# A change to a kernel

A Trainium2 kernel in raw Bass. Each change is traced through the code before it is run; then its result is given, and at the end why.

## The inputs

From the reference program:

~~~python
D_MODEL = 1024
BATCH = 1
SEQ = 1024
DEPTH = 1
CHUNK = 64
D_MIX = D_MODEL
HEAD_DIM = 64
D_A = D_MIX // 2
D_B = D_MIX - D_A
N_HEADS_A = D_A // HEAD_DIM
N_HEADS_B = D_B // HEAD_DIM
N_IDX_HEADS = 16
IDX_DIM = 64
TOPK_MAX = 256
ROPE_THETA = 500000.0
ROT_DIM = HEAD_DIM // 4
IDX_ROT_DIM = IDX_DIM // 4
RET_THETA = 10000.0
Q_BLOCK = 128
N_GROUPS = 4
EXPERTS_PER_GROUP = 8
N_EXPERTS = N_GROUPS * EXPERTS_PER_GROUP
TOP_K_FINE = 2
D_EXPERT = D_MODEL // 2
MOE_BLOCK = 128
EPS = 1e-6
SPLITS = (D_A, D_A, D_A, N_IDX_HEADS * IDX_DIM, IDX_DIM, N_IDX_HEADS, D_B, D_B, D_B, D_B)
D_IN = sum(SPLITS)
kernel_name = 'hybrid_dsa_retention_hmoe_block'
_drawn_inputs = setup_inputs
def setup_inputs(seed: int = 0) -> dict:
    key = jax.random.key(seed)
    ks = jax.random.split(key, 16)
    nrm = jax.random.normal
    D = D_MODEL
    x = nrm(ks[0], (BATCH, SEQ, D), jnp.float32)
    c = nrm(ks[1], (BATCH, D), jnp.float32)
    offs = jax.random.randint(ks[2], (BATCH, 1), 0, 4096)
    positions = (offs + jnp.arange(SEQ)[None, :]).astype(jnp.int32)
    w_ada = nrm(ks[3], (DEPTH, D, 6 * D), jnp.float32) * (0.5 * D ** -0.5)
    b_ada = 0.01 * nrm(ks[4], (DEPTH, 6 * D), jnp.float32)
    g_norm_mix = 1.0 + 0.01 * nrm(ks[5], (DEPTH, D), jnp.float32)
    w_in = nrm(ks[6], (DEPTH, D, D_IN), jnp.float32) * D ** -0.5
    w_o = nrm(ks[7], (DEPTH, D_MIX, D), jnp.float32) * D_MIX ** -0.5
    g_norm_ffn = 1.0 + 0.01 * nrm(ks[8], (DEPTH, D), jnp.float32)
    w_router_group = nrm(ks[9], (DEPTH, D, N_GROUPS), jnp.float32) * D ** -0.5
    w_router_expert = nrm(ks[10], (DEPTH, N_GROUPS, D, EXPERTS_PER_GROUP), jnp.float32) * D ** -0.5
    w_up = nrm(ks[11], (DEPTH, N_EXPERTS, D, D_EXPERT), jnp.float32) * D ** -0.5
    w_gate = nrm(ks[12], (DEPTH, N_EXPERTS, D, D_EXPERT), jnp.float32) * D ** -0.5
    w_down = nrm(ks[13], (DEPTH, N_EXPERTS, D_EXPERT, D), jnp.float32) * D_EXPERT ** -0.5
    g_norm_final = 1.0 + 0.01 * nrm(ks[14], (D,), jnp.float32)
    return {'x': x, 'c': c, 'positions': positions, 'w_ada': w_ada, 'b_ada': b_ada,
            'g_norm_mix': g_norm_mix, 'w_in': w_in, 'w_o': w_o, 'g_norm_ffn': g_norm_ffn,
            'w_router_group': w_router_group, 'w_router_expert': w_router_expert,
            'w_up': w_up, 'w_gate': w_gate, 'w_down': w_down, 'g_norm_final': g_norm_final}
def setup_inputs(seed=0):
    import zlib
    import numpy as np
    out = dict(_drawn_inputs(seed))
    spreads = {}
    factors = {'g_norm_mix': 3.696, 'g_norm_ffn': 3.459, 'g_norm_final': 5.791}
    for name, (base, spread) in spreads.items():
        noise = np.random.default_rng([zlib.crc32(name.encode()), seed]).standard_normal(out[name].shape)
        drawn = base * np.exp(spread * noise) if base else spread * noise
        out[name] = jnp.asarray(drawn.astype(out[name].dtype))
    for name, factor in factors.items():
        out[name] = (out[name] * factor).astype(out[name].dtype)
    return out
~~~

## The kernel

This version passes the check below. Parts that the changes do not touch are left out, as marked.

~~~python
from contextlib import ExitStack
import numpy as np
import concourse.bass as bass
from concourse import mybir
F32 = mybir.dt.float32
F32R = mybir.dt.float32r
I32 = mybir.dt.int32
I8 = mybir.dt.int8
I16 = mybir.dt.int16
BF16 = mybir.dt.bfloat16
ALU = mybir.AluOpType
ACT = mybir.ActivationFunctionType
X_AXIS = mybir.AxisListType.X
P = 128
D = 1024
S = 1024
T = S // P
KD = D // P
HD = 64
HA, HB = 8, 8
# ... lines 21 to 29 left out
MAX_ITEMS = 2 * S // P + NE
# ... lines 31 to 38 left out
TILES = (0, 1, 2, 3, 4, 5, 6, 7)
WO_ORDER = (4, 5, 6, 7, 0, 1, 2, 3)
SMALLEST = 2.0 ** -126
ROUND = 12582912.0
NO_TOKEN = 4096
TWO_PI = 2.0 * np.pi
PI_HI = 6.28125
PI_MID = float(np.float32(np.round((TWO_PI - PI_HI) * 2**20) / 2**20))
PI_LO = float(np.float32(TWO_PI - PI_HI - PI_MID))
PI_IN = 3.1415925
KEYS_AT, KEYS = 2560, 80
CHUNKS = (("qi0", 1536, 512), ("qi1", 2048, 512), ("qb", 2640, 512), ("kb", 3152, 512),
          ("vb", 3664, 512), ("gb", 4176, 512), ("qa", 0, 512), ("ka", 512, 512), ("va", 1024, 512))
INDEX, RETAIN, ATTEND = 0, 2, 6
FIRST_SCORED = TOPK // P
SCORED = range(FIRST_SCORED, T)
ACC_OFF = {i: sum(P * (j + 1) for j in SCORED if j < i) for i in SCORED}
ACC_ALL = sum(P * (j + 1) for j in SCORED)
SELECT = ((7, 4, 3), (6, 5, 2))
SELECT_STEPS = 32 * len(SELECT)
def constant_table():
    p = np.arange(P)
    parts = {}
    parts["ident"] = np.eye(P)
    parts["before"] = (p[:, None] < p[None, :])
    parts["causal"] = (p[None, :] >= p[:, None])
    inv_a = np.float32(500000.0) ** (-np.arange(8, dtype=np.float32) / np.float32(8))
    inv_b = np.float32(10000.0) ** (-np.arange(32, dtype=np.float32) / np.float32(32))
    parts["invf"] = np.tile(np.concatenate([inv_a, inv_b])[None], (P, 1))
    lg = np.log1p(-np.exp2(-5.0 - np.arange(HB)))
    parts["kfac"] = np.exp(-(p[:, None] + 1.0) * lg[None]) * HD ** -0.5
    parts["xi"] = np.exp((p[:, None] + 1.0) * lg[None])
    parts["carry"] = np.tile(np.repeat(np.exp(P * lg), HD)[None], (P, 1))
    parts["unseen"] = np.tile(np.where(p < HD, 1.0, 0.0)[:, None], (1, HD))
    parts["desc"] = np.tile(np.arange(8, 0, -1)[None], (P, 1))
    parts["iota"] = np.tile(np.arange(P)[None], (P, 1))
    parts["even"] = np.tile(2 * np.arange(MAX_ITEMS // 2)[None], (P, 1))
    parts["need"] = np.tile([[511.0 - P * (i + 1) for g in SELECT for i in g]], (P, 1))
    parts["token"] = p[:, None] + P * np.arange(T)[None] - NO_TOKEN
    at, off = {}, 0
    for name, a in parts.items():
        at[name] = (off, off + a.shape[1])
        off += a.shape[1]
    return np.ascontiguousarray(np.concatenate([np.asarray(a, np.float32) for a in parts.values()], 1)), at
CONST, CONST_AT = constant_table()
class Own:
    def __init__(self, engine, step):
        self.engine, self.step, self.count = engine, step, {}
        self.last = None
    def go(self, instruction, sem=None):
        sem = sem or self.step
        instruction.then_inc(sem, 1)
        self.count[sem.name] = self.count.get(sem.name, 0) + 1
        self.last = (sem, self.count[sem.name])
    def wait(self):
        self.engine.wait_ge(*self.last)
    def __call__(self, instruction, sem=None):
        self.go(instruction, sem)
        self.wait()
def block_kernel(nc, x, ccol, pos, w_ada, b_cols, b_gt1, b_sc2, b_sh2, b_gt2, g_cols, g_ffn, g_final, w_in, w_o, w_router,
                 w_up, w_gate, w_down, const, out):
    ctx = ExitStack()
    with ctx:
        def sb(name, shape, dt=F32):
            return ctx.enter_context(nc.sbuf_tensor(name, shape, dt))
# ... lines 104 to 107 left out
        q_dram = nc.dram_tensor("q_dram", (P, 4, S), F32).ap()
        k_dram = nc.dram_tensor("k_dram", (P, 4, S), F32).ap()
        b_dram = nc.dram_tensor("b_dram", (4, S, DMIX), F32).ap()
        yb_dram = nc.dram_tensor("yb_dram", (S, DMIX), F32).ap()
        x1_dram = nc.dram_tensor("x1_dram", (S, D), F32).ap()
        xn_dram = nc.dram_tensor("xn_dram", (S, D), F32).ap()
        y_dram = nc.dram_tensor("y_dram", (MAX_ITEMS * P, D), F32).ap()
        before = ExitStack()
# ... lines 116 to 159 left out
        WK = sb("WK", [P, 10000])
        ada_late = WK[:, 5904:10000].rearrange("p (a k c) -> p a k c", a=2, k=2)
        late_sum = [WK[:, a:a + 512] for a in (8704, 9216)]
# ... lines 163 to 177 left out
        L = sb("L", [P, T, 36])
        cosT, sinT, nsinT = tab[:, 0], tab[:, 1], tab[:, 2]
        def work(spec):
            out_, off = {}, 0
            for name, shape in spec:
                n = int(np.prod(shape))
                v = WK[:, off:off + n]
                if len(shape) == 2:
                    v = v.rearrange("p (a b) -> p a b", a=shape[0])
                elif len(shape) == 3:
                    v = v.rearrange("p (a b c) -> p a b c", a=shape[0], b=shape[1])
                out_[name] = v
                off += n
            assert off <= 10000, off
            return out_
        W0 = work([("sq", (D,)), ("mac", (2, D)), ("ang", (T, 40)), ("k", (T, 40)), ("r", (T, 40)), ("c", (T, 40))])
        WA = work([("tmp", (3, 512)), ("s1", (128,)), ("s2", (128,)), ("trq", (2, 512)), ("R", (3, 1024))])
        w_keys = WK[:, 4352:4992].rearrange("p (k c) -> p k c", k=KD)
        keys_turned = WK[:, 0:1024]
        keys = WK[:, 1024:1664].rearrange("p (t c) -> p t c", t=T)
        key_rows = WK[:, 1664:2688].rearrange("p (t c) -> p t c", t=T)
        key_s1, key_s2 = [WK[:, a:a + 128].rearrange("p (t a d) -> p t a d", t=T, a=2) for a in (2688, 4992)]
        W = {}
        x_slot = BIG[:, 16384:20480], BIGR[:, 16384:20480], BIGR[:, 20480:24576]
        y_slot = KV[:, 0:4096], KVR[:, 0:4096], KVR[:, 4096:8192]
        slots = [(WK[:, 5904:10000], WKR[:, 5904:10000], ACCR[:, 0:4096]), y_slot, y_slot, x_slot, y_slot, x_slot, y_slot,
                 x_slot, y_slot]
        W.update({n: [by_k(part) for part in parts] for n, parts in enumerate(slots)})
        EV = [WK[:, 2816 + 512 * n:3328 + 512 * n] for n in range(4)]
# ... lines 207 to 214 stand in the diff
        sel_keep, sel_key, sel_flip, sel_try, sel_low = [WK[:, 9758 + 6 * n:9764 + 6 * n].bitcast(I32) for n in range(5)]
        signs = {i: Wk[:, a:a + P * (i + 1) // 4].bitcast(I8)
                 for i, a in ((7, 0), (4, 256), (3, 416), (6, 544), (5, 768))}
        signs[2] = WK[:, 9788:9884].bitcast(I8)
        sel_eq = Wk[:, 0:512].bitcast(BF16)
        sel_run = Wk[:, 512:1024].bitcast(I16)
        WC = work([("S", (3, 1024)), ("PT", (2, 512)),
                   ("yb", (512,)), ("yT", (8, P)), ("h2T", (8, P)), ("sq", (D,))])
        yhi = WKR[:, 7680:8704].rearrange("p (k n) -> p k n", k=KD)
        ylo = WKR[:, 4608:5632].rearrange("p (k n) -> p k n", k=KD)
        WC["bias01"] = sb("bias01", [P, 256])[:, :]
        WC["wr"] = sb("wr", [P, 8 * 36])[:, :]
        WC["q"] = [v.rearrange("p (s j n) -> p s j n", s=2, j=4) for v in (KV[:, 9216:10240], KV[:, 6144:7168])]
        def queries(i):
            return WC["q"][0 if i < 2 else 1][:, i % 2]
        PT = [WC["PT"][:, 0], WC["PT"][:, 1], KV[:, 5120:5632], KV[:, 5632:6144]]
        WC["gt1"] = KV[:, 8192:9216]
        WC["x"] = KV[:, 4096:5120]
        WC["sc2"] = BIG[:, 4096:5120]
        WC["sh2"] = BIG[:, 5120:6144]
        WC["g"] = BIG[:, 6144:7168]
        WR = work([("e1", (T, NE)), ("e2", (T, NE)), ("A", (T, NE)), ("pre", (T, NE)), ("V", (T, NE)),
                   ("tmp", (T, NE)), ("f", (T, 8)), ("f2", (T, 8)), ("o1", (T, 8)), ("o2", (T, 8)),
                   ("ca", (T, 8)), ("G", (T, NG)), ("cg", (T, NG)), ("m", (T,)), ("gm", (T,)), ("t1", (T,)),
                   ("t2", (T,)), ("e2x", (T,)), ("cnt", (NE,)), ("nb", (NE,)), ("ends", (2, NE)), ("start", (NE,)),
                   ("row", (2, T)), ("q", (2, T)), ("r", (2, T)), ("col", (1,)), ("place", (1,)), ("it", (MAX_ITEMS * NE,)),
                   ("ef", (64,)), ("h", (64,))])
        WR["ohp"] = WK[:, 6312:6312 + 16 * P].rearrange("p (r n) -> p r n", r=16)
        WR["ohi"] = WK[:, 8360:8360 + 16 * 2 * TBL].rearrange("p (r a n) -> p r a n", r=16, a=2)
# ... lines 244 to 247 left out
        WF["x"] = [WK[:, 6312 + D * s:6312 + D * (s + 1)] for s in range(2)] + \
            [WK[:, 1024:2048]] + [KV[:, a:a + D] for a in (4096, 6144, 7168, 8192)] + [BIG[:, 17 * D:18 * D]]
        WF["gf"] = WK[:, 8360:8360 + D]
# ... lines 251 to 260 left out
        PS = ctx.enter_context(nc.psum_tensor("PS", [P, 8, 512], F32))
# ... lines 262 to 268 left out
        G = Signals()
# ... lines 270 to 307 left out
        def tile(t):
            return slice(P * t, P * (t + 1))
# ... lines 310 to 322 left out
        for i in range(T + 1):
# ... lines 324 to 327 left out
            if i < T:
                order.append(("rows", i))
        uses7 = []
        for kind, n in order:
            if kind == "late":
                uses7.append(("late", n, 0))
            if kind == "rows":
                uses7.append(("rows", n, 0))
# ... lines 336 to 356 left out
        PEELED = 3
# ... lines 358 to 371 left out
        def _(sp):
# ... lines 373 to 392 left out
            def load_rows(name, n, t):
                sp.dma_start(WB[name], b_dram[n, tile(t), :]).then_inc(G("ld_bqk" if name in "qk" else f"ld_b{name}"), 16)
            for n in range(RETAIN, ATTEND):
# ... lines 396 to 398 left out
                for t in range(T):
# ... lines 400 to 404 left out
                    sp.dma_start(b_dram[n - RETAIN, tile(t), :], EV[m % 4]).then_inc(G(f"st_ev{m % 4}"), 16)
                    if n == ATTEND - 1 and t == T // 2:
                        for j in range(4):
                            sp.wait_ge(G(f"st_ev{j}"), 16 * 6)
# ... lines 409 to 412 left out
            for j in range(4):
                sp.wait_ge(G(f"st_ev{j}"), 16 * 8)
# ... lines 415 to 417 left out
            def store_retained(t):
                sp.wait_ge(G("b_out"), t + 1)
                sp.dma_start(yb_dram[tile(t), :], WB["y"]).then_inc(G("st_yb"), 16)
# ... lines 421 to 484 left out
            def half(item, i, s, q):
# ... lines 486 to 496 left out
            def step(i, s, last):
                for q in GATE:
                    half(i, i, s, q)
                if not known(i, 1):
                    for q in DOWN:
                        half(i - 1, i, s, q)
                for q in UP:
                    half(i, i, s, q)
# ... lines 505 to 508 left out
            for q in DOWN:
                half(count(rounds) - 1, count(rounds), TAIL, q)
# ... lines 511 to 513 left out
            sp.dma_start(WF["gf"], g_final).then_inc(G("ld_gf"), 16)
            sp.wait_ge(G("m_end"), 1)
            sp.dma_start(WF["x"][T - 1], x1_dram[tile(T - 1), :]).then_inc(G(f"ld_x{T - 1}"), 16)
            for t in range(T):
                sp.wait_ge(G("f_out"), t + 1)
                sp.dma_start(out[tile(t), :], WF["x"][t]).then_inc(G(f"slot{t % NF}"), 16)
            for s in range(NF):
                sp.wait_ge(G(f"slot{s}"), 16 + 16 * (T // NF))
        @block.gpsimd
        def _(pool):
            own = Own(pool, G("pool_step"))
            tt = nc.gpsimd.tensor_tensor
            own.go(nc.gpsimd.memset(expo[:, :], -0.5))
            own(nc.gpsimd.memset(zero[:, :], 0.0), G("pool_set"))
            own(nc.gpsimd.memset(ones[:, :], 1.0), G("pool_set"))
            own(nc.gpsimd.memset(WC["bias01"], 0.0), G("pool_set"))
            pool.wait_ge(G("norm_ms"), 1)
            own(tt(small[:, 8:16], small[:, 0:8], expo[:, :], ALU.pow), G("norm_rs"))
            for n in range(LATE_STEPS):
                group, k = divmod(n, 4)
                pool.wait_ge(*((G("late_used"), n) if n else (G("a_proj"), T)))
                for a in range(2):
                    pool.dma_start(ada_late[:, a], wada_v[:, LATE[2 * group + a][1], 2 * k:2 * k + 2])\
                        .then_inc(G("ld_late"), 16)
            for m in range(2 * T):
                ev = EV[m % 4]
                ev3 = ev.rearrange("p (h d) -> p h d", h=HB)
                pool.wait_ge(G("b_split"), m + 1)
                if m < T:
                    own(tt(ev, ev, SWAPPED[m % 2], ALU.add), G("b_added"))
# ... lines 544 to 552 stand in the diff
            for t in range(T):
                b_root(t)
            for k in range(4, KD):
                pool.wait_ge(G("w_hi"), 4 * (ATTEND + 3) + WO_ORDER.index(k) + 1)
                own.go(tt(wo_lo[:, k], wo[:, k], wo_hi[k].bitcast(F32), ALU.subtract), G("wo_lo"))
            for kind, n in order:
                if kind == "norm":
                    pool.wait_ge(G("norm_ms"), T + n + 2)
                    own(tt(small[:, 49:50], small[:, 48:49], expo[:, 0:1], ALU.pow), G("norm_rs"))
            pool.wait_ge(G("c_ytr"), T)
            pool.wait_ge(G("b7_ready"), len(uses7))
            own(nc.gpsimd.memset(WM["Xg"], 0.0), G("xg_clear"))
            pool.wait_ge(G("r_done"), 1)
            pool.wait_ge(G("st_xn"), 16 * T)
            def take_index(column, s):
                nc.gpsimd.tensor_copy(gidx[:, s:s + 1], column).then_inc(G("m_idx"), 1)
            def gather(s):
                nc.gpsimd.indirect_dma_start(
                    out=WM["Xg"][:, s], out_offset=None, in_=xn_dram,
                    in_offset=bass.IndirectOffsetOnAxis(ap=gidx[:, s:s + 1], axis=0),
                    bounds_check=S - 1, oob_is_err=False).then_inc(G(f"ld_rows{s}"), 16)
            def take_weight(i, s):
                column = tw[:, i:i + 1] if known(i, PEELED + 1) else tw[:, bass.ds(i, 1)]
                nc.gpsimd.tensor_copy(wcol[:, s:s + 1], column).then_inc(G("m_w"), 1)
            for i in range(2):
                take_index(tbl[:, i:i + 1], i)
            pool.wait_ge(G("m_idx"), 2)
            gather(0)
            rounds = nc.gpsimd.value_load(items[0:1, 63:64], min_val=1, max_val=MOST_ROUNDS)
            pool.wait_ge(G("r_done"), 2)
# ... lines 583 to 607 left out
        def _(act):
            own = Own(act, G("act_step"))
            A = nc.scalar.activation
            for t in range(T):
                act.wait_ge(G(f"ld_x{t}"), 16)
                own(A(W0["sq"], xall[:, t, :], ACT.Square, accum_out=small[:, 16 + t:17 + t]), G("norm_sq"))
# ... lines 614 to 616 left out
            own.go(A(flat(sinT), flat(W0["r"]), ACT.Sin))
            own.go(A(flat(nsinT), flat(W0["r"]), ACT.Sin, scale=-1.0))
            own(A(flat(cosT), flat(W0["c"]), ACT.Sin), G("rope_tab"))
            for t in range(T):
                act.wait_ge(G("xt_ready"), t + 1)
                b = 4 + 2 * (t % 2)
                own.go(A(hT[:, :, tile(t)], PS[:, b:b + 2, :].rearrange("p b (k n) -> p (b k) n", k=4), ACT.Copy),
                       G("hT_raw"))
            act.wait_ge(G("pool_set"), 1)
            def zero_rows(n):
                n, h = divmod(n, 2)
                rows = slice(n * MAX_ITEMS // 4 * P, (n + 1) * MAX_ITEMS // 4 * P)
                act.dma_start(y_dram[rows, 512 * h:512 * h + 512].rearrange("(i p) c -> p i c", p=P),
                              zero[:, :].unsqueeze(1).to_broadcast([P, MAX_ITEMS // 4, 512]))\
                    .then_inc(G(f"st_y{h}"), 16)
            def split_high(n, part=None):
                act.wait_ge(G(f"ld_w{n % 3}"), 16 * (n // 3 + 1))
                raw_, _, hi = W[n]
                for k in range(0, KD, 2) if part is None else (2 * part,):
                    own.go(A(hi[:, k:k + 2], raw_[:, k:k + 2], ACT.Copy), G("w_hi"))
            def hidden_high(half):
                part = slice(512 * half, 512 * half + 512)
                for k in range(KD):
                    act.wait_ge(G("hT_ready"), KD * half + k + 1)
                    own.go(A(hT_hi[:, k, part], hT[:, k, part], ACT.Copy), G("hT_hi"))
            def a_copy(u):
# ... lines 643 to 654 left out
                own.go(A(dst, PS[:, bank_of(u), 0:w], ACT.Copy), G("a_copied"))
            hidden_high(0)
            act.wait_ge(G("key_pe"), 1)
            own.go(A(keys_turned[0:KEYS, 0:512], PS[0:KEYS, 6, :], ACT.Copy), G("key_act"))
# ... lines 659 to 661 left out
            own.go(A(keys_turned[0:KEYS, 512:1024], PS[0:KEYS, 7, :], ACT.Copy), G("key_act"))
            act.wait_ge(G("key_pe"), 3)
            own.go(A(keys.rearrange("p (b t) c -> p b t c", b=2),
                     PS[:, 6:8, 0:4 * KEYS].rearrange("p b (t c) -> p b t c", t=4), ACT.Copy), G("key_act"))
            for u in range(TURN1):
                a_copy(u)
                if u == 3:
                    split_high(1)
                if u % 2 == 0:
                    zero_rows(u // 2)
            for u in range(NU):
                K = cols_of(FIRST_SCORED + u // NIH)
                b = 2 * (u % 3)
                act.wait_ge(G("sc_ready"), u + 1)
                if u >= 3:
                    act.wait_ge(G("sc_acc"), u - 2)
                own.go(A(WA["R"][:, u % 3, 0:K], PS[:, b:b + 2, :].rearrange("p b c -> p (b c)")[:, 0:K], ACT.Relu),
                       G("sc_relu"))
                if u >= NU // 2 and u % SPLIT_AT == 0 and u < NU // 2 + 4 * SPLIT_AT:
                    split_high(RETAIN, (u - NU // 2) // SPLIT_AT)
            for group in range(2):
                act.wait_ge(G("late_used"), LATE_STEPS)
                own.go(A(late_sum[group], PS[:, 6 + group, :], ACT.Copy, scale=1.0 / 32), G("late_sum"))
            def count_above(n):
                group = n % 2
                act.wait_ge(G(f"sel_try{group}"), n // 2 + 1)
                for j, i in enumerate(SELECT[group]):
                    K, col = cols_of(i), 3 * group + j
                    own.go(A(signs[i], ACC[:, ACC_OFF[i]:ACC_OFF[i] + K], ACT.Sign,
                             bias=sel_try.bitcast(F32)[:, col:col + 1], accum_out=sel_count[:, col:col + 1]),
                           G(f"sel_counted{group}"))
            counts = iter(range(SELECT_STEPS))
            def count_some(most):
                for n in [n for _, n in zip(range(most), counts)]:
                    count_above(n)
# ... lines 697 to 706 stand in the diff
                n, t = divmod(u, T)
                if n >= RETAIN + 2:
                    m = u - FIRST[RETAIN]
                    act.wait_ge(G("a_proj"), u + 1)
                    if n == RETAIN + 2:
                        act.wait_ge(G("b_added"), 2 * T)
                    act.wait_ge(G(f"st_ev{m % 4}"), 16 * (m // 4))
                    own.go(A(EV[m % 4], PS[:, bank_of(u), :], ACT.Copy if n == RETAIN + 2 else ACT.Silu), G("b_copied"))
                if t == 3:
                    split_high(n + 1)
                count_some(1 + u % 2)
            for step in range(3 * T):
                t, part = divmod(step, 3)
                a_copy(FIRST[ATTEND] + step)
                if part == 0:
                    b_evacuate(t)
                if step == 3:
                    split_high(ATTEND + 1)
                if step == T + 3:
                    split_high(ATTEND + 2)
                count_some(2)
            def exponent(u):
                i, h = divmod(u, HA)
                S_ = WC["S"][:, u % 3, 0:cols_of(TILES[i])]
                act.wait_ge(G("c_soft"), u + 1)
                own.go(A(S_, S_, ACT.Exp, bias=nmax[:, u % 4:u % 4 + 1], scale=-1.0, accum_out=ssum[:, i % 2, h:h + 1]),
                       G("c_exp"))
            def choice_exponents(n):
                some = slice((T - 1) * n, T - 1 + n)
                act.wait_ge(G("r_arg"), n + 1)
                own.go(A(WR["cg"][:, some], WR["cg"][:, some], ACT.Exp))
                own.go(A(WR["e2x"][:, some], WR["e2x"][:, some], ACT.Exp), G("r_exp"))
            for kind, i in order:
                if kind == "choose" and i == 1:
                    choice_exponents(0)
                if kind == "heads":
# ... lines 743 to 748 left out
                    for g in range(groups(i)):
                        for h in range(lo, hi):
# ... lines 751 to 755 left out
                            own.go(A(PT[n % 4][:, 0:w], PS[:, 4 + n % 2, 0:w], ACT.Copy), G("c_pt"))
# ... lines 757 to 760 left out
                    if 2 <= quarter < 6:
                        for k in WO_ORDER[2 * quarter - 4:2 * quarter - 2]:
                            act.wait_ge(G("ld_w0" if k >= 4 else "ld_w1"), 64)
                            own.go(A(wo_hi[k], wo[:, k], ACT.Copy), G("w_hi"))
                if kind == "rows":
# ... lines 766 to 768 left out
                    own.go(A(yhi[:, 4:8], PS[:, 4, :].rearrange("p (k n) -> p k n", k=4), ACT.Copy),
                           G("c_yThi"))
                    act.wait_ge(G("c_y"), i + 1)
                    own.go(A(yhi[:, 0:4], WC["yT"][:, 0:4], ACT.Copy), G("c_yhi"))
                if kind == "norm":
# ... lines 774 to 777 left out
                    own.go(A(WC["sq"], WC["x"], ACT.Square, accum_out=small[:, 52:53]), G("norm_sq"))
                if kind == "turn":
# ... lines 780 to 782 left out
                    if i < T - 1:
                        own.go(A(WC["h2T"], PS[:, 4:6, :].rearrange("p b (k n) -> p (b k) n", k=4), ACT.Copy), G("c_h2"))
                    else:
                        for h in range(2):
                            act.wait_ge(G("c_htr"), T + h)
                            own.go(A(WC["h2T"][:, 4 * h:4 * h + 4], PS[:, 4 + h, :].rearrange("p (k n) -> p k n", k=4),
                                     ACT.Copy), G("c_h2"))
            choice_exponents(1)
            def high(i, s, q):
# ... lines 792 to 795 left out
                nc.scalar.activation(whi[:, slot], raw[:, q], ACT.Copy).then_inc(G("m_hi"), 1)
            def high_rows(i, s):
                act.wait_ge(G("m_xtr"), i + 1)
                nc.scalar.activation(xhi[:, s], PS[:, 0:2, :].rearrange("p b (k n) -> p (b k) n", k=4), ACT.Copy)\
                    .then_inc(G("m_xhi"), 1)
            def store(i, s):
                act.wait_ge(G("m_yd"), i + 1)
                rows = slice(i * P, (i + 1) * P) if known(i, PEELED) else bass.ds(i * P, P)
                act.dma_start(y_dram[rows, :], WM["Y"][:, s]).then_inc(G(f"st_y{s}"), 16)
            def high_hidden(i):
                act.wait_ge(G("m_htr"), i + 1)
                nc.scalar.activation(hhi[:, :, :], PS[:, 4, :].rearrange("p (k n) -> p k n", k=KF), ACT.Copy)\
# ... lines 808 to 837 left out
            own(A(small[:, 62:63], expo[:, 0:1], ACT.Copy), G("m_end"))
            for t in range(T):
                act.wait_ge(G("f_sum"), t + 1)
                own(A(WF["sq"], WF["x"][t], ACT.Square, accum_out=f_sq[t]), G("norm_sq"))
        @block.vector
        def _(dve):
# ... lines 844 to 881 left out
            for half in range(2):
                for k in range(KD):
                    part = hT[:, k, 512 * half:512 * half + 512]
                    own.go(V.tensor_scalar(part, part, mod[:, 0, k:k + 1], mod[:, 1, k:k + 1], ALU.mult, ALU.add),
                           G("hT_ready"))
            def rotate_part(v, t, heads):
# ... lines 888 to 891 left out
                half = [P, heads, 8]
                own.go(V.tensor_tensor(s1, v, cosT[:, t, 0:8].unsqueeze(1).unsqueeze(1).to_broadcast(wide),
                                       ALU.mult))
                own.go(V.tensor_tensor(s2[:, :, 0], v[:, :, 1], nsinT[:, t, 0:8].unsqueeze(1).to_broadcast(half),
                                       ALU.mult))
                own(V.tensor_tensor(s2[:, :, 1], v[:, :, 0], sinT[:, t, 0:8].unsqueeze(1).to_broadcast(half),
# ... lines 898 to 927 left out
            def hidden_low(half):
                part = slice(512 * half, 512 * half + 512)
                dve.wait_ge(G("key_pe"), half + 1)
                for k in range(KD):
                    dve.wait_ge(G("hT_hi"), KD * half + k + 1)
# ... lines 933 to 939 left out
            own.go(V.tensor_scalar(wsc[:, :, :], keys[:, :, 64:80], NIH ** -0.5 * HD ** -0.5, None, ALU.mult))
# ... lines 941 to 946 left out
            for half in range(2):
                rows = key_rows[:, :, 64 * half:64 * half + 16].rearrange("p t (a d) -> p t a d", a=2)
                own.go(V.tensor_tensor(rows, key_s1, key_s2, ALU.add), G("key_dve") if half else None)
            for half in range(2):
                dve.wait_ge(G("key_pe"), half + 4)
                own.go(V.tensor_copy(kiD[:, 512 * half:512 * half + 512], PS[:, 6 + half, :]), G("key_dve"))
# ... lines 953 to 979 left out
            def narrow(n):
                bit, group = 31 - n // 2, n % 2
                some = slice(3 * group, 3 * group + 3)
# ... lines 983 to 1002 left out
            def select():
# ... lines 1004 to 1025 left out
                for i, col in columns:
                    K = cols_of(i)
                    acc = ACC[:, ACC_OFF[i]:ACC_OFF[i] + K]
                    at = slice(col, col + 1)
# ... lines 1030 to 1050 left out
            def negated_logits(u):
# ... lines 1052 to 1054 left out
                bias = WC["bias01"][:, 256 - K:256] if n < FIRST_SCORED else ACC[:, ACC_OFF[n]:ACC_OFF[n] + K]
                b = 2 * (u % 2)
                dve.wait_ge(G("c_qk"), u + 1)
                if u >= 3:
                    pi, ph = divmod(u - 3, HA)
                    dve.wait_ge(G("c_tr"), pt_index(pi, ph, groups(pi) - 1) + 1)
                own.go(V.tensor_tensor_reduce(
                    out=WC["S"][:, u % 3, 0:K], in0=PS[:, b:b + 2, :].rearrange("p b c -> p (b c)")[:, 0:K],
                    in1=bias, scale=-HD ** -0.5, scalar=3.0e38, op0=ALU.add, op1=ALU.min,
                    accum_out=nmax[:, u % 4:u % 4 + 1]), G("c_soft"))
            def b_rotate(u):
                m = u - FIRST[RETAIN]
                dve.wait_ge(G("a_proj"), u + 1)
                if m >= 2:
                    dve.wait_ge(G("b_added"), m - 1)
                if m >= 4:
                    dve.wait_ge(G(f"st_ev{m % 4}"), 16 * (m // 4))
                t = u % T
                src = PS[:, bank_of(u), :].rearrange("p (h a d) -> p h a d", h=HB, a=2)
                a4 = EV[m % 4].rearrange("p (h a d) -> p h a d", h=HB, a=2)
                b4 = SWAPPED[m % 2].rearrange("p (h a d) -> p h a d", h=HB, a=2)
                half = [P, HB, 32]
                own.go(V.tensor_tensor(a4, src, cosT[:, t, 8:40].unsqueeze(1).unsqueeze(1)
                                       .to_broadcast([P, HB, 2, 32]), ALU.mult))
                own.go(V.tensor_tensor(b4[:, :, 0], src[:, :, 1],
                                       nsinT[:, t, 8:40].unsqueeze(1).to_broadcast(half), ALU.mult))
                own.go(V.tensor_tensor(b4[:, :, 1], src[:, :, 0],
                                       sinT[:, t, 8:40].unsqueeze(1).to_broadcast(half), ALU.mult), G("b_split"))
            def b_mask(t):
                dve.wait_ge(G("b_s"), t + 1)
# ... lines 1085 to 1091 stand in the diff
            def b_finish(t):
                dve.wait_ge(G("b_y"), t + 1)
                if t >= 1:
                    dve.wait_ge(G("st_yb"), 16 * t)
                y = WB["y"]
                y3 = y.rearrange("p (h d) -> p h d", h=HB)
                sq3 = WB["sq"].rearrange("p (h d) -> p h d", h=HB)
                per = [P, HB, HD]
                own(V.tensor_tensor(y3, PS[:, 4, :].rearrange("p (h d) -> p h d", h=HB),
                                    c("xi").unsqueeze(2).to_broadcast(per), ALU.mult), G("b_yread"))
                yield
                if t < T - 1:
                    kv = PS[:, 5, :].rearrange("p (j e) -> p j e", j=4)
                    dve.wait_ge(G("b_kv"), t + 1)
                    if t >= 1:
                        own(V.tensor_tensor(WB["st"], WB["st"], kv, ALU.add))
                        src = WB["st"]
                    else:
                        src = kv
                    own(V.tensor_tensor(WB["st"], src, c("carry").rearrange("p (j e) -> p j e", j=4), ALU.mult),
                        G("b_state"))
                own(V.tensor_reduce(small[:, 24:32], y3, X_AXIS, ALU.add))
                own(V.tensor_scalar(small[:, 24:32], small[:, 24:32], 1.0 / HD, None, ALU.mult))
                own(V.tensor_tensor(y3, y3, small[:, 24:32].unsqueeze(2).to_broadcast(per), ALU.subtract))
                own(V.tensor_tensor(sq3, y3, y3, ALU.mult))
                own(V.tensor_reduce(small[:, 24:32], sq3, X_AXIS, ALU.add))
                own(V.tensor_scalar(small[:, 32:40], small[:, 24:32], 1.0 / HD, EPS, ALU.mult, ALU.add), G("norm_ms"))
                dve.wait_ge(G("ld_bg"), 16 * (t + 1))
                own(V.tensor_tensor(y, y, WB["g"], ALU.mult))
# ... lines 1121 to 1155 left out
            def choose(a, b):
                some = slice(a, b)
                n = b - a
                at = {name: WR[name][:, some] for name in ("e1", "e2", "A", "tmp", "f", "f2", "o1", "o2", "ca", "G", "cg",
# ... lines 1160 to 1182 left out
                own(V.tensor_tensor(at["A"], at["e1"], at["e2"], ALU.add))
                for t in range(a, b):
                    total = WR["pre"][:, t + 1] if t + 1 < T else WR["cnt"]
                    own(V.tensor_tensor(total, WR["pre"][:, t], WR["A"][:, t], ALU.add), G("r_dve") if t + 1 == b else None)
# ... lines 1187 to 1190 left out
            for kind, i in order:
# ... lines 1192 to 1208 left out
                if kind == "late":
                    row, h = LATE[i // 2][0], i % 2
                    dve.wait_ge(*{"gt1": (G("ld_w2"), 64), "gt2": (G("ld_k0"), 48)}.get(row, (G("ld_c"), 16 * 4)))
                    part = slice(512 * h, 512 * h + 512)
# ... lines 1213 to 1219 left out
                if kind == "rows":
# ... lines 1221 to 1226 left out
                    dve.wait_ge(G("b7_ready"), at7[("rows", i, 0)] + 1)
# ... lines 1228 to 1237 left out
                if kind == "mix":
# ... lines 1239 to 1244 left out
                    part = slice(512 * h, 512 * h + 512)
# ... lines 1246 to 1285 left out
            own(V.scalar_tensor_tensor(WR["V"], WR["start"].unsqueeze(1).to_broadcast([P, T, NE]), float(P), rank,
                                       ALU.mult, ALU.add))
# ... lines 1288 to 1291 left out
                own(V.tensor_reduce(WR["row"][:, e], WR["tmp"], X_AXIS, ALU.add))
# ... lines 1293 to 1302 left out
            for e in range(2):
                some = slice(8 * e, 8 * e + 8)
# ... lines 1305 to 1319 left out
                own(V.tensor_copy(srow[:, e, :], WR["row"][:, e]))
# ... lines 1321 to 1386 left out
        def _(pe):
            mm, tr = nc.tensor.matmul, nc.tensor.transpose
            def split_product(out_, x_hi, x_lo, w_hi, w_lo, first, final):
                mm(out_, x_hi, w_hi, start=first, stop=False)
                mm(out_, x_hi, w_lo, start=False, stop=False)
                return mm(out_, x_lo, w_hi, start=False, stop=final)
            def turn_rows(rows, bank):
                for k in range(KD):
                    last = tr(PS[:, bank + k // 4, P * (k % 4):P * (k % 4) + P], rows[:, P * k:P * k + P], ident)
# ... lines 1396 to 1403 left out
            for s in range(2):
                pe.wait_ge(G("mac_done"), s + 1)
                for k in range(KD):
                    last = mm(PS[:, s, k:k + 1], W0["mac"][:, s, P * k:P * k + P], ones[:, 0:1], start=True, stop=True)
# ... lines 1408 to 1434 left out
            for half in range(2):
                for k in range(KD):
                    pe.wait_ge(G("hT_ready"), KD * half + k + 1)
                    last = mm(PS[0:KEYS, 6 + half, :], w_keys[:, k, :], hT[:, k, 512 * half:512 * half + 512],
# ... lines 1439 to 1459 left out
            def late_products(n):
                group, k2 = divmod(n, 4)
                pe.wait_ge(G("ld_late"), 32 * (n + 1))
                for k in range(2):
                    for a in range(4):
                        last = mm(PS[32 * a:32 * a + 32, 6 + group, :], cc[:, 2 * k2 + k:2 * k2 + k + 1].to_broadcast([P, 32]),
# ... lines 1466 to 1470 left out
            for u in range(NU):
# ... lines 1472 to 1475 left out
                for b in range((K + 511) // 512):
                    w = min(512, K - 512 * b)
                    rows = slice(HD * (h % 2), HD * (h % 2) + HD)
                    last = mm(PS[:, 2 * (u % 3) + b, 0:w], qiT[rows, h // 2, tile(i)],
                              kiD[rows, 512 * b:512 * b + w], start=True, stop=True)
# ... lines 1481 to 1486 left out
            def query_keys(i, lo):
                K = cols_of(TILES[i])
                if lo == 0:
                    if i == 0:
                        pe.wait_ge(G("ld_k0"), 32)
                    pe.wait_ge(G(f"ld_q{i % 2}"), 16 * (i // 2 + 1))
                if HA * i + lo >= 2:
                    pe.wait_ge(G("c_soft"), HA * i + lo)
                for b in range((K + 511) // 512):
                    w = min(512, K - 512 * b)
                    for h in (lo, lo + 1):
                        rows = slice(HD * (h % 2), HD * (h % 2) + HD)
                        last = mm(PS[:, 2 * (h % 2) + b, 0:w], queries(i)[rows, h // 2, :],
                                  kaT[rows, h // 2, 512 * b:512 * b + w], start=True, stop=True)
                        if w < 512 or 512 * b + w == K:
                            last.then_inc(G("c_qk"), 1)
            def retain_turn(t):
                pe.wait_ge(G("ld_bqk"), 32 * (t + 1))
                if t >= 1:
                    pe.wait_ge(G("b_yread"), t)
                for j in range(4):
                    last = tr(PS[:, 4, P * j:P * j + P], WB["q"][:, P * j:P * j + P], ident)
                last.then_inc(G("b_trq"), 1)
                if t >= 1:
                    pe.wait_ge(G("b_state"), t)
                for j in range(4):
                    last = tr(PS[:, 5, P * j:P * j + P], WB["k"][:, P * j:P * j + P], ident)
                last.then_inc(G("b_trk"), 1)
            def retain_scores(t):
                pe.wait_ge(G("b_qbd"), t + 1)
# ... lines 1517 to 1525 stand in the diff
                    for j in range(4):
                        last = mm(PS[:, 5, P * j:P * j + P], WB["k"][:, P * j:P * j + P], WB["v"][:, P * j:P * j + P],
                                  start=True, stop=True)
                    last.then_inc(G("b_kv"), 1)
            def retain_values(t):
# ... lines 1531 to 1539 stand in the diff
                t, part = divmod(step, 3)
                project(FIRST[ATTEND] + step)
                if 1 <= step <= 2 * T:
                    a_turn(TURN1 + step - 1)
                (retain_turn, retain_scores, retain_values)[part](t)
            pe.wait_ge(G("a_copied"), NCOPY)
            pe.wait_ge(G("a_evac"), NTURN)
            query_keys(0, 0)
            for name in ("b_yread", "b_sm"):
                pe.wait_ge(G(name), T)
            pe.wait_ge(G("b_state"), T - 1)
            def bank7(use):
                if at7[use] >= 1:
                    pe.wait_ge(G("b7_free"), at7[use])
            def turn_weights(i, h, g):
                n = pt_index(i, h, g)
                if g == 0:
                    pe.wait_ge(G("c_exp"), HA * i + h + 1)
                if n >= 2:
                    pe.wait_ge(G("c_pt"), n - 1)
                for b in range(4 * g, min(4 * g + 4, TILES[i] + 1)):
                    last = tr(PS[:, 4 + n % 2, P * (b % 4):P * (b % 4) + P],
                              WC["S"][:, (HA * i + h) % 3, P * b:P * b + P], ident)
                last.then_inc(G("c_tr"), 1)
            def values(i, lo, g):
                n = pt_index(i, lo, g)
                pe.wait_ge(G("c_pt"), n + 2)
                if lo == 0 and g == 0 and i >= 1:
                    pe.wait_ge(G("c_y"), i)
                for b in range(4 * g, min(4 * g + 4, TILES[i] + 1)):
                    for h in (lo, lo + 1):
                        rows = slice(HD * (h % 2), HD * (h % 2) + HD)
                        last = mm(PS[rows, 6, P * (h // 2):P * (h // 2) + P], va[:, b, HD * h:HD * h + HD],
                                  PT[(n + h % 2) % 4][:, P * (b % 4):P * (b % 4) + P], start=(b == 0), stop=(b == TILES[i]))
                last.then_inc(G("c_pv"), 1)
            def rank_tokens(a, b):
                rank = PS[:, 0, NE * a:NE * b]
                mm(rank, c("before"), WR["A"][:, a:b].rearrange("p t e -> p (t e)"), start=True, stop=False)
                return mm(rank, ones[:, :], WR["pre"][:, a:b].rearrange("p t e -> p (t e)"), start=False, stop=True)
            for kind, i in order:
# ... lines 1580 to 1600 left out
                if kind == "rows":
                    pe.wait_ge(G("c_over"), i + 1)
                    bank7(("rows", i, 0))
                    for h in range(HA):
                        rows = slice(HD * (h % 2), HD * (h % 2) + HD)
                        last = mm(PS[rows, 7, P * (h // 2):P * (h // 2) + P],
                                  ssum[:, i % 2, h:h + 1].to_broadcast([P, HD]), ident, start=True, stop=True)
# ... lines 1608 to 1615 left out
                if kind == "late":
                    rows = slice(32 * (i % 4), 32 * (i % 4) + 32)
                    pe.wait_ge(G("late_sum"), 2)
                    bank7(("late", i, 0))
                    mm(PS[:, 7, :], ones[rows, :], late_sum[i // 4][rows, :], start=True, stop=True)\
                        .then_inc(G("b7_ready"), 1)
                if kind == "mix":
# ... lines 1623 to 1627 left out
                    part = slice(512 * h, 512 * h + 512)
# ... lines 1629 to 1648 left out
                if kind == "route":
# ... lines 1650 to 1652 left out
                    for k in range(KD):
                        if i == T - 1 and k == 4:
                            pe.wait_ge(G("c_h2"), T + 1)
                        last = mm(PS[:, 7, 0:36], WC["h2T"][:, k, :], WC["wr"][:, 36 * k:36 * k + 36],
# ... lines 1657 to 1659 left out
            mm(PS[:, 1, 0:NE], ones[:, :], WR["cnt"], start=True, stop=True).then_inc(G("r_pe"), 1)
            rank_tokens(T - 1, T).then_inc(G("r_pe"), 1)
            pe.wait_ge(G("r_dve"), 3)
            mm(PS[0:1, 3, 0:P], WR["col"], ident, start=True, stop=True).then_inc(G("r_pe"), 1)
            for n in range(2 * T):
                if n % T == 0:
                    pe.wait_ge(G("r_oh"), n // T + 1)
                last = mm(PS[:, 2, 0:2 * TBL], WR["ohp"][:, n], WR["ohi"][:, n].rearrange("p a n -> p (a n)"),
# ... lines 1668 to 1679 left out
            def rows_half(i, s, q, bank):
# ... lines 1681 to 1683 left out
                for k in range(4):
                    part = slice(512 * k, 512 * k + 512)
# ... lines 1686 to 1694 left out
            def down(i, s):
# ... lines 1696 to 1698 left out
                for q in DOWN:
                    n, slot = place(i, s, q)
                    pe.wait_ge(G("m_lo"), n + 1)
                    for h in range(2):
                        for k in range(2):
                            part = slice(1024 * k + 512 * h, 1024 * k + 512 * h + 512)
# ... lines 1705 to 1728 left out
def kernel(**inputs):
    import concourse.bacc as _bacc
    from concourse.bass_utils import run_bass_kernel_spmd as _run
    a = {k: np.asarray(v) for k, v in inputs.items()}
# ... lines 1733 to 1735 left out
    wr = np.concatenate([a["w_router_group"][0], a["w_router_expert"][0].transpose(1, 0, 2).reshape(D, NE)], 1)
    arrays = {
# ... lines 1738 to 1741 left out
        "b_cols": np.stack([cols(b[1]), cols(b[0])], 1),
        "b_gt1": np.broadcast_to(b[2], (P, D)),
        "b_sc2": np.broadcast_to(b[4], (P, D)),
        "b_sh2": np.broadcast_to(b[3], (P, D)),
        "b_gt2": np.broadcast_to(b[5], (P, D)),
        "g_cols": cols(a["g_norm_mix"][0]),
        "g_ffn": np.broadcast_to(a["g_norm_ffn"][0], (P, D)),
        "g_final": np.broadcast_to(a["g_norm_final"], (P, D)),
# ... lines 1750 to 1759 left out
    for name, v in arrays.items():
        v = np.ascontiguousarray(v)
        given[f"in_{name}"] = v
        args[name] = nc.dram_tensor(f"in_{name}", v.shape, mybir.dt.from_np(v.dtype), kind="ExternalInput").ap()
    args["out"] = nc.dram_tensor(_OUT, (S, D), F32, kind="ExternalOutput").ap()
    block_kernel(nc, **args)
    r = _run(nc, [given], core_ids=[0])
    return r.results[0][_OUT].reshape(1, S, D)
~~~

## The check

Each version is built for the chip and then run in the instruction-level simulator with its race detector on. The run must end, and the outputs must be finite and agree with the reference within bounds. A version can fail by a data race, a semaphore race, a deadlock, NaN or inf, wrong values, a read of memory that it has not written, or a refusal by the build. The simulator fills memory that was never written with NaN and refuses most reads of bytes that still belong to an earlier tile.

## Change 1, to the kernel above

~~~diff
--- before.py
+++ after.py
@@ -207,8 +207,7 @@
         SWAPPED = [WK[:, 4864 + 512 * n:5376 + 512 * n] for n in range(2)]
         WB = {name: WK[:, a:a + 512] for name, a in (("y", 4864), ("sq", 5376), ("q", 5888), ("k", 6400), ("v", 6912),
                                                      ("g", 7424))}
-        WB["qBD"] = WK[:, 2816:3840].rearrange("p (j h n) -> p j h n", j=4, h=2)
-        WB["kT"], WB["st"] = [WK[:, a:a + 512].rearrange("p (j n) -> p j n", j=4) for a in (3840, 4352)]
+        WB["qT"], WB["kT"], WB["st"] = [WK[:, a:a + 512].rearrange("p (j n) -> p j n", j=4) for a in (2816, 3840, 4352)]
         WB["S"] = KV[:, 8192:9216].rearrange("p (h n) -> p h n", h=HB)
         Wk = KV[:, 9216:10240]
         sel_count, sel_thr, sel_next, sel_tmp, sel_ties = [WK[:, 9728 + 6 * n:9734 + 6 * n] for n in range(5)]
@@ -544,9 +543,6 @@
                 else:
                     own(tt(ev, ev, SWAPPED[m % 2], ALU.add))
                     own(tt(ev3, ev3, c("kfac").unsqueeze(2).to_broadcast([P, HB, HD]), ALU.mult), G("b_added"))
-            for j in range(4):
-                pool.wait_ge(G(f"st_ev{j}"), 16 * 8)
-            own(nc.gpsimd.memset(WB["qBD"].rearrange("p j h n -> p (j h n)"), 0.0), G("b_clear"))
             def b_root(t):
                 pool.wait_ge(G("norm_ms"), t + 2)
                 own(tt(small[:, 40:48], small[:, 32:40], expo[:, :], ALU.pow), G("norm_rs"))
@@ -697,10 +693,9 @@
             def b_evacuate(t):
                 act.wait_ge(G("b_trq"), t + 1)
                 if t == 0:
-                    act.wait_ge(G("b_clear"), 1)
-                pq = PS[:, 4, :].rearrange("p (j n) -> p j n", j=4)
-                own.go(A(WB["qBD"][0:64, :, 0, :], pq[0:64], ACT.Copy))
-                own.go(A(WB["qBD"][64:128, :, 1, :], pq[64:128], ACT.Copy), G("b_qbd"))
+                    for j in range(4):
+                        act.wait_ge(G(f"st_ev{j}"), 16 * 8)
+                own.go(A(WB["qT"], PS[:, 4, :].rearrange("p (j n) -> p j n", j=4), ACT.Copy), G("b_qbd"))
                 act.wait_ge(G("b_trk"), t + 1)
                 own.go(A(WB["kT"], PS[:, 5, :].rearrange("p (j n) -> p j n", j=4), ACT.Copy), G("b_kT"))
             for u in range(FIRST[RETAIN], FIRST[ATTEND]):
@@ -1085,7 +1080,7 @@
                 if t >= 1:
                     dve.wait_ge(G("b_y"), t)
                 for half in range(2):
-                    own.go(V.tensor_tensor(WB["S"][:, 4 * half:4 * half + 4],
+                    own.go(V.tensor_tensor(WB["S"].rearrange("p (j a) n -> p a j n", a=2)[:, half],
                                            PS[:, 6 + half, :].rearrange("p (h n) -> p h n", h=4),
                                            c("causal").unsqueeze(1).to_broadcast([P, 4, P]), ALU.mult),
                            G("b_sm") if half else None)
@@ -1517,9 +1512,10 @@
                 pe.wait_ge(G("b_kT"), t + 1)
                 if t >= 1:
                     pe.wait_ge(G("b_sm"), t)
-                for j in range(4):
-                    last = mm(PS[:, 6 + j // 2, 256 * (j % 2):256 * (j % 2) + 256], WB["kT"][:, j, :],
-                              WB["qBD"][:, j].rearrange("p h n -> p (h n)"), start=True, stop=True)
+                for h in range(HB):
+                    rows = slice(HD * (h % 2), HD * (h % 2) + HD)
+                    last = mm(PS[:, 6 + h % 2, P * (h // 2):P * (h // 2) + P], WB["kT"][rows, h // 2, :],
+                              WB["qT"][rows, h // 2, :], start=True, stop=True)
                 last.then_inc(G("b_s"), 1)
                 pe.wait_ge(G("ld_bv"), 16 * (t + 1))
                 if t < T - 1:
@@ -1531,9 +1527,9 @@
                 pe.wait_ge(G("b_sm"), t + 1)
                 for h in range(HB):
                     o = PS[:, 4, HD * h:HD * h + HD]
+                    rows = slice(HD * (h % 2), HD * (h % 2) + HD)
                     if t >= 1:
-                        mm(o, WB["qBD"][:, h // 2, h % 2, :], WB["st"][:, h // 2, HD * (h % 2):HD * (h % 2) + HD],
-                           start=True, stop=False)
+                        mm(o, WB["qT"][rows, h // 2, :], WB["st"][rows, h // 2, rows], start=True, stop=False)
                     last = mm(o, WB["S"][:, h, :], WB["v"][:, HD * h:HD * h + HD], start=(t == 0), stop=True)
                 last.then_inc(G("b_y"), 1)
             for step in range(3 * T):
~~~

### Trace

1. The diff in order.
- Views: `WB["qBD"]` (WK 2816:3840) goes. `WB["qT"]` comes at WK 2816:3328 as [P,4,128]; `kT` (3840:4352) and `st` (4352:4864) keep their places.
- GPSIMD: four `st_ev{j}` waits and the memset that raised `b_clear` go.
- ScalarE `b_evacuate`: the `b_clear` wait becomes four `st_ev{j} >= 128` waits at t = 0. Two half-partition copies become one full copy of bank 4 into `qT`, raising `b_qbd`.
- VectorE `b_mask`: the output view of `S` is strided over heads.
- TensorE `retain_scores`: four 128-row products 256 wide become eight 64-row products 128 wide, banks 6 and 7.
- TensorE `retain_values`: the `q·st` product uses 64 rows, bank 4.

2. The view list. Three names meet three offsets, 2816, 3840 and 4352, each 512 wide, split as `"p (j n) -> p j n", j=4`, so n = 128. `EV[0]` is 2816:3328, `EV[1]` 3328:3840, `EV[2]` 3840:4352, `EV[3]` 4352:4864. So `qT` lies on EV[0], `kT` on EV[2] and `st` on EV[3]. WK 3328:3840 is no longer written by this phase. The printed later user there is `WC["PT"]` (3072:4096), and ScalarE writes its slots before TensorE reads them.

3. Is `qT` ever written while an EV[0] store is still reading it? The loop over n = 2..5 and t = 0..7 issues 32 stores, eight on each `st_ev{m % 4}`, each adding 16, for a final 128. ScalarE now waits `act.wait_ge(G(f"st_ev{j}"), 16 * 8)` for every j before its first write. Since 128 is the full sum, no partial completion from two stores in flight can meet it. The Trainium skill's DMA page warns of exactly that filling-in for shared semaphores, but here no later store exists to fill the count. `kT` is written after `qT` on the same engine, hence after the same wait.

4. `st` is written by VectorE and `st_ev3` at its full 128 is not among its printed waits. The chain is `b_y`, raised by TensorE after `b_sm`, after `b_s`, after `b_qbd`, which ScalarE raises only after the four waits. So `st` over EV[3] is ordered.

5. Removing GPSIMD from the chain could uncover `y` (4864:5376), which lies on `SWAPPED[0]`, read by GPSIMD. Previously `b_clear` came after all those adds. What orders the read now? In ScalarE's earlier loop, `if n == RETAIN + 2: act.wait_ge(G("b_added"), 2 * T)` waits for all 16 additions. `b_evacuate(0)` follows in program order, and `b_finish` follows through `b_qbd`, `b_s`, `b_sm` and `b_y`. `sq` over `SWAPPED[1]` closes by the same wait.

6. GPSIMD now reaches `b_root(0)` earlier. It waits `norm_ms >= 2`; the first increment is the early norm and the second comes from `b_finish(0)`. So `small[:, 32:40]` is written before it is read. Later `wo_lo` work waits on a `w_hi` count, which does not rest on the removed block. The printed lines hold no other use of `b_clear`; sections of each engine are left out.

7. Can the new ScalarE wait deadlock? SP's stores need `b_added` (GPSIMD, fed by VectorE's `b_split`) and `b_copied` (ScalarE, already issued in the u loop). None of these needs `b_qbd`. The old path was the same dependency through one more engine, so no cycle is added.

8. Evacuation. In and out are both [128,4,128] fp32, PSUM to SBUF, legal for ScalarE. At t = 1, is `qT` overwritten while TensorE still reads it for t = 0? `retain_turn(1)` waits `b_yread >= 1`, which follows `b_y` of t = 0, raised by the last product of `retain_values(0)`. Only then do the transposes raise `b_trq` to 2. The t = 7 trip is the same with `b_yread >= 7`. `retain_scores` waits for both `b_qbd` and `b_kT`, so bank 4 has been read before `retain_values` rewrites it.

9. Scores. For h = 0, rows 0:64, bank 6, columns 0:128; h = 1, rows 64:128, bank 7, columns 0:128; h = 2, rows 0:64, bank 6, columns 128:256; h = 7, rows 64:128, bank 7, columns 384:512. Stationary is `kT[rows, j]`, 64 by 128; moving is `qT[rows, j]`, 64 by 128; output is 128 by 128. The old product multiplied the other 64 rows by zeros, so the values agree. Row starts 0 and 64 are legal tile positions, and `kT` and `qT` start at the same partition.

10. Row tiles 0 and 64 may run at once. Do they meet in one bank? The PSUM page of the Trainium skill makes two row tiles writing one bank × quadrant a collision. Even heads go only to bank 6 and odd heads only to bank 7, so every pair from different tiles is in different banks. Had the old placement `6 + j // 2` been kept, heads 0 and 1 would have shared bank 6; `PS[:, 6 + h % 2, ...]` prevents it. Each product has its own start and stop, so clearing bits of a neighbouring column loses no data.

11. One increment, on h = 7, covers both banks. The TensorE page of the Trainium skill states that matmuls complete in program order even across tiles, so `b_s` also implies h = 6 in bank 6. The next trip waits `b_sm >= t` before overwriting, and `b_sm` is raised by the second masked half on VectorE, after the bank 6 half.

12. Mask. `"p (j a) n -> p a j n"` with a = 2, then `[:, half]`, gives [P,4,128] whose entry j is head 2j + half. Bank 6 + half holds that head at columns 128j. For half = 1, j = 3 this is head 7 in bank 7 at 384, matching step 9. The two halves cover all eight heads, so `S[:, h, :]` is wholly written. One input is PSUM and one SBUF, which is allowed.

13. Values. At t = 0 there is no `q·st` and `start=True` is on the `S·v` product. At t = 3, h = 5: rows 64:128, `qT[64:128, 2]` with `st[64:128, 2, 64:128]`, output columns 320:384. Using `rows` as the free slice gives the same columns as the old `HD * (h % 2)` slice. `st` was fully written by VectorE, and `retain_turn(t)` waits `b_state >= t`.

14. All of these write bank 4, so do row tiles 0 and 64 collide here? The sequence is: h = 0 on rows 0:64, h = 0 on 128 rows, h = 1 on rows 64:128, h = 1 on 128 rows. Each 64-row product is separated from one on the other half by a 128-row product, which occupies both halves, and completion is in program order. The collision measured in the Trainium skill is between different row tiles of one tiling mode; it does not spell out a 64-row tile next to a full one. Because that full product shares every row group with its neighbours, there is no disjoint pair to run side by side. In accumulation, `start=True` precedes the `S·v` add with no other group between them.

15. After the last trip, TensorE waits `b_yread` and `b_sm` at T. `WC["S"]` slot 2 (2048:3072) overlaps `qT`; its first write waits `c_qk >= 3`, raised after every `retain_values` product. `PT[0]` (3072:3584) overlaps `qT` at 3072:3328 and is written only after `c_tr`, likewise later on TensorE.

16. Weighing. The order of the stores, the reuse of `SWAPPED`, the head permutation and the row-tile banks all close. The riskiest access is the 64-row products in one PSUM region; `6 + h % 2` closes the scores and the interleaved 128-row `S·v` product closes bank 4. What remains is a use of `b_clear` in an unprinted line, or a stricter view of mixed tile sizes. The forecast is a pass.

Verdict before the run: it passes the check (chance of passing: 88 in 100).

### Result

The version failed with a data race.

~~~text
PsumBankConflict: PSUM bank conflict (core 0): PE WRITE(PS) and the earlier PE WRITE(PS) both use PSUM bank 4, partitions 0-31, and nothing orders them: the earlier instruction is PE instruction #1765 and engine PE is only synchronized with PE instructions through #1732. PSUM collision: two Tensor Engine matmuls from different row tiles (stationary operands at SBUF partitions 0 and 64, tiling mode 64x128) write the same PSUM bank quadrant (partitions 0-127 and 0-127) without ordering. The PE array runs different row tiles of one tiling mode concurrently; on trn2 this is NRT error 1004 (PSUM_COLLISION) at 4 or more fp32 columns per matmul and silently wrong sums at 1-2 columns.
Prior Instruction I-7981 :  PE Matmult wait:S[b_sm]>=2 out=[dt.float32@PS_set+2048:[[4096, 128], [1, 64]]] in=[dt.float32@WK_set+4352:[[10000, 64], [1, 64]], dt.float32@WK_set+2816:[[10000, 64], [1, 128]]] start_tensor_calc=True stop_tensor_calc=False tile_size=(64, 128) tile_position=(0, 0) 
Current Instruction I-7983 :  PE Matmult out=[dt.float32@PS_set+2112:[[4096, 128], [1, 64]]] in=[dt.float32@WK_set+644416:[[10000, 64], [1, 64]], dt.float32@WK_set+642816:[[10000, 64], [1, 128]]] start_tensor_calc=True stop_tensor_calc=False tile_size=(64, 128) tile_position=(64, 0) 
~~~

## Trying a fix

The message names two TensorE writes to bank 4. At t = 1, I-7981 is head 0: `qT` rows 0:64 (2816) against `st` (4352), row tile 0. I-7983 is head 1: its 642816 and 644416 are partition 64 plus 2816 and 4416, row tile 64. The line `mm(o, WB["qT"][rows, ...` made both 64-row. Step 14 took the 128-row `S·v` product between them for ordering; the check does not, nor does queue order. The heads' columns are disjoint, but bank and quadrants are shared. A repair must keep one row tile in bank 4. Full `qT` rows do so once `st` holds zeros across heads, which a masked `carry` supplies without `qBD` or its memset. `retain_scores` already separates its tiles by bank.

~~~diff
--- before.py
+++ after.py
@@ -69,5 +69,6 @@
     parts["kfac"] = np.exp(-(p[:, None] + 1.0) * lg[None]) * HD ** -0.5
     parts["xi"] = np.exp((p[:, None] + 1.0) * lg[None])
-    parts["carry"] = np.tile(np.repeat(np.exp(P * lg), HD)[None], (P, 1))
+    parts["carry"] = np.where(p[:, None] // HD == np.arange(HB * HD)[None] // HD % 2,
+                              np.repeat(np.exp(P * lg), HD)[None], 0.0)
     parts["unseen"] = np.tile(np.where(p < HD, 1.0, 0.0)[:, None], (1, HD))
     parts["desc"] = np.tile(np.arange(8, 0, -1)[None], (P, 1))
@@ -1528,7 +1529,7 @@
                 for h in range(HB):
                     o = PS[:, 4, HD * h:HD * h + HD]
-                    rows = slice(HD * (h % 2), HD * (h % 2) + HD)
                     if t >= 1:
-                        mm(o, WB["qT"][rows, h // 2, :], WB["st"][rows, h // 2, rows], start=True, stop=False)
+                        mm(o, WB["qT"][:, h // 2, :], WB["st"][:, h // 2, HD * (h % 2):HD * (h % 2) + HD],
+                           start=True, stop=False)
                     last = mm(o, WB["S"][:, h, :], WB["v"][:, HD * h:HD * h + HD], start=(t == 0), stop=True)
                 last.then_inc(G("b_y"), 1)
~~~

Every product into bank 4 in this phase now uses all 128 rows, so no two row tiles meet there. The mask keeps 128 by 512 entries, so `CONST_AT` does not move; finite cross-head sums in `kv` become zeros at every `carry` multiply, and each head adds only zeros from its neighbour. Counts and waits are unchanged. The remaining risk is a left-out second use of `carry`, or a later fault hidden by this one, such as a left-out wait on `b_clear`. Chance of passing: 88 in 100.

The patched version passed the check.

The run confirms that the pair of 64-row writes in bank 4 is gone; the patched version was not run on a chip. The patch cures the fault and adds no wait. It gives up the 64-row form of `q·st`, but keeps `qT` and the split scores. The two hunks were tested together. "A repair must keep one row tile in bank 4" was too strict: by the rule in the message, the two row tiles could also write different banks, or a semaphore wait could order them. "Every product into bank 4 in this phase" guesses at left-out lines such as `project`.

## Why change 1 failed

Two row tiles of one tiling mode may not write one bank and quadrant without ordering; the message states this rule, and issue order on TensorE did not satisfy it. Before the change, full-height `qBD`, with zeros in the other head's rows, kept all eight `q·st` products in one row tile. Whether a chip overlaps the pair across the full-height product remains open here.

The trace in hindsight. Step 14 asked the right question and closed it wrongly: "Because that full product shares every row group with its neighbours, there is no disjoint pair to run side by side." Program-order completion, which the step cited, does not exclude overlap: the TensorE page that step 11 cites shows tiles starting about 4 ns apart while finishing in order.

The step itself named a 64-row tile beside a full one as unsettled, and should have left the question open. In the printed code, `rows` alternates 0:64 and 64:128, `o` stays in bank 4, and no wait stands inside the head loop. That was enough to see two row tiles in one bank with nothing but issue order between them.

Step 16 repeats the error in "the interleaved 128-row `S·v` product closes bank 4". Step 10 holds for the scores: `PS[:, 6 + h % 2, ...]` keeps the tiles in separate banks, and the patched version still does so.

To carry over. When a full-height matmul is split into row tiles, check that products from different row tiles of one tiling mode write different PSUM banks, or different 32-partition quadrants of one bank, or have between them an explicit drain or a wait on TensorE that covers the earlier product. A full-height matmul issued in between earned no ordering in this check.
